# Expert phase: where the tensor engine makes up its tail-row semaphore counts for items without a tail

A Trainium2 kernel in raw Bass, reviewed for correctness before it was run.

## The reference

~~~python
import math
import jax, jax.numpy as jnp
from jax import lax
import numpy as np
D_MODEL = 1024
BATCH = 1
SEQ = 1024
DEPTH = 1
DEC_BATCH = 8
DEC_SEQ = 4
PAST_LEN = 8192
PAGE_SIZE = 128
D_A = D_MODEL // 2
H_A = 4
DK = D_A // H_A
DV = D_A // H_A
D_B = D_MODEL - D_A
POOL_WINDOWS = (2, 4, 8, 16)
POOL_GROUP = D_B // len(POOL_WINDOWS)
POOL_HIST = max(POOL_WINDOWS) - 1
D_MIX = D_A + D_B
D_IN = 4 * D_A + D_B
CHUNK = 64
N_EXPERTS = 32
TOP_K = 4
D_FF = 1024
SWIGLU_LIMIT = 7.0
SWIGLU_ALPHA = 1.702
EPS = 1e-6
kernel_name = "hymba_hgrn2_pool_moe_adaln_step"
def rmsnorm(x, w):
    xf = x.astype(jnp.float32)
    y = xf * lax.rsqrt(jnp.mean(xf * xf, axis=-1, keepdims=True) + EPS) * w.astype(jnp.float32)
    return y.astype(x.dtype)
def hgrn2_mix(q, f_pre, i, g, lb, head_norm, S0):
    f32 = jnp.float32
    Bn, T, _ = q.shape
    f = lb.astype(f32) + (1.0 - lb.astype(f32)) * jax.nn.sigmoid(f_pre.astype(f32))
    logf = jnp.log(f)
    k = 1.0 - f
    qa = jax.nn.silu(q.astype(f32))
    def heads(a):
        return a.reshape(Bn, T, H_A, -1).transpose(0, 2, 1, 3)
    qh, kh, gh, vh = heads(qa), heads(k), heads(logf), heads(i.astype(f32))
    C = min(CHUNK, T)
    n = -(-T // C)
    pad = n * C - T
    def chunks(a):
        a = jnp.pad(a, ((0, 0), (0, 0), (0, pad), (0, 0)))
        return a.reshape(Bn, H_A, n, C, a.shape[-1]).transpose(2, 0, 1, 3, 4)
    mask = jnp.tril(jnp.ones((C, C), dtype=bool))[:, :, None]
    def step(S, inp):
        qc, kc, vc, gc = inp
        b = jnp.cumsum(gc, axis=2)
        o_inter = jnp.einsum('bhtk,bhkv->bhtv', qc * jnp.exp(b), S)
        diff = b[:, :, :, None, :] - b[:, :, None, :, :]
        decay = jnp.exp(jnp.where(mask, diff, -jnp.inf))
        A = jnp.einsum('bhtk,bhsk,bhtsk->bhts', qc, kc, decay)
        o = o_inter + jnp.einsum('bhts,bhsv->bhtv', A, vc)
        b_last = b[:, :, -1:, :]
        S_new = jnp.exp(b_last[:, :, 0, :, None]) * S + jnp.einsum(
            'bhsk,bhsv->bhkv', kc * jnp.exp(b_last - b), vc)
        return S_new, o
    S, o = lax.scan(step, S0.astype(f32), (chunks(qh), chunks(kh), chunks(vh), chunks(gh)))
    o = o.transpose(1, 2, 0, 3, 4).reshape(Bn, H_A, n * C, DV)[:, :, :T]
    o = o * lax.rsqrt(jnp.mean(o * o, axis=-1, keepdims=True) + EPS) * head_norm.astype(f32)[None, :, None, :]
    o = o.transpose(0, 2, 1, 3).reshape(Bn, T, D_A) * jax.nn.silu(g.astype(f32))
    return o.astype(q.dtype), S
def pool_mix(v, hist, start, w_pool, pool_scale):
    f32 = jnp.float32
    T = v.shape[1]
    full = jnp.concatenate([hist.astype(v.dtype), v], axis=1)
    cs = jnp.pad(jnp.cumsum(full.astype(f32), axis=1), ((0, 0), (1, 0), (0, 0)))
    pos = start + jnp.arange(T) + 1
    outs = []
    for gi, w in enumerate(POOL_WINDOWS):
        ch = slice(gi * POOL_GROUP, (gi + 1) * POOL_GROUP)
        s = cs[:, POOL_HIST + 1:POOL_HIST + 1 + T, ch] - cs[:, POOL_HIST + 1 - w:POOL_HIST + 1 - w + T, ch]
        cnt = jnp.minimum(pos, w).astype(f32)[None, :, None]
        d = s / cnt - v[:, :, ch].astype(f32)
        outs.append(jnp.einsum('btc,cd->btd', d, w_pool[gi].astype(f32)))
    y = jnp.concatenate(outs, axis=-1) * pool_scale.astype(f32)
    return y.astype(v.dtype), full[:, -POOL_HIST:]
def moe(h, w_router, b_router, w_gu, b_gu, w_down, b_down):
    shp = h.shape
    hf = h.reshape(-1, shp[-1])
    n = hf.shape[0]
    logits = (hf @ w_router + b_router).astype(jnp.float32)
    top_val, top_idx = lax.top_k(logits, TOP_K)
    probs = jax.nn.softmax(top_val, axis=-1)
    flat_e = top_idx.reshape(-1)
    flat_tok = jnp.arange(n * TOP_K) // TOP_K
    order = jnp.argsort(flat_e)
    e_sorted = flat_e[order]
    tok_sorted = flat_tok[order]
    group_sizes = jnp.bincount(flat_e, length=N_EXPERTS).astype(jnp.int32)
    xs = hf[tok_sorted]
    gu = lax.ragged_dot(xs, w_gu, group_sizes) + b_gu[e_sorted]
    gate = jnp.minimum(gu[:, :D_FF], SWIGLU_LIMIT)
    up = jnp.clip(gu[:, D_FF:], -SWIGLU_LIMIT, SWIGLU_LIMIT)
    act = gate * jax.nn.sigmoid(SWIGLU_ALPHA * gate) * (up + 1.0)
    out = lax.ragged_dot(act.astype(w_down.dtype), w_down, group_sizes) + b_down[e_sorted]
    out = out * probs.reshape(-1)[order][:, None].astype(out.dtype)
    y = jax.ops.segment_sum(out, tok_sorted, num_segments=n)
    return y.reshape(shp).astype(h.dtype)
def layer(x, c, S0, hist, start, lb, w_ada, b_ada, norm1, norm2, w_in, hgrn_norm,
          w_pool, pool_scale, w_out, w_router, b_router, w_gu, b_gu, w_down, b_down):
    mod = (jax.nn.silu(c) @ w_ada + b_ada)[:, None, :]
    sh1, sc1, g1, sh2, sc2, g2 = jnp.split(mod, 6, axis=-1)
    h = rmsnorm(x, norm1) * (1 + sc1) + sh1
    u = h @ w_in
    q, f_pre, i, g, v = jnp.split(u, [D_A, 2 * D_A, 3 * D_A, 4 * D_A], axis=-1)
    o_a, S = hgrn2_mix(q, f_pre, i, g, lb, hgrn_norm, S0)
    o_b, new_hist = pool_mix(v, hist, start, w_pool, pool_scale)
    mix = jnp.concatenate([o_a, o_b], axis=-1) @ w_out
    x = x + g1 * mix
    h2 = rmsnorm(x, norm2) * (1 + sc2) + sh2
    x = x + g2 * moe(h2, w_router, b_router, w_gu, b_gu, w_down, b_down)
    return x, S, new_hist
def setup_inputs(seed: int = 0) -> dict:
    key = jax.random.key(seed)
    ks = jax.random.split(key, 24)
    f32 = jnp.float32
    nrm = lambda k, shp, s: jax.random.normal(k, shp, f32) * s
    return {
        "x_prompt": nrm(ks[0], (BATCH, SEQ, D_MODEL), 1.0),
        "x_sample": nrm(ks[1], (DEC_BATCH, DEC_SEQ, D_MODEL), 1.0),
        "state_hgrn": nrm(ks[2], (DEPTH, DEC_BATCH, H_A, DK, DV), 0.5),
        "state_pool": nrm(ks[3], (DEPTH, DEC_BATCH, POOL_HIST, D_B), 1.0),
        "c_prompt": nrm(ks[4], (BATCH, D_MODEL), 1.0),
        "c_sample": nrm(ks[5], (DEC_BATCH, D_MODEL), 1.0),
        "w_ada": nrm(ks[6], (DEPTH, D_MODEL, 6 * D_MODEL), 0.5 * D_MODEL ** -0.5),
        "b_ada": nrm(ks[7], (DEPTH, 6 * D_MODEL), 0.02),
        "norm1": 1.0 + nrm(ks[8], (DEPTH, D_MODEL), 0.02),
        "norm2": 1.0 + nrm(ks[9], (DEPTH, D_MODEL), 0.02),
        "w_in": nrm(ks[10], (DEPTH, D_MODEL, D_IN), D_MODEL ** -0.5),
        "lower_bounds": nrm(ks[11], (DEPTH + 1, D_A), 0.5),
        "hgrn_norm": 1.0 + nrm(ks[12], (DEPTH, H_A, DV), 0.02),
        "w_pool": nrm(ks[13], (DEPTH, len(POOL_WINDOWS), POOL_GROUP, POOL_GROUP), POOL_GROUP ** -0.5),
        "pool_scale": 1.0 + nrm(ks[14], (DEPTH, D_B), 0.1),
        "w_out": nrm(ks[15], (DEPTH, D_MIX, D_MODEL), D_MIX ** -0.5),
        "w_router": nrm(ks[16], (DEPTH, D_MODEL, N_EXPERTS), D_MODEL ** -0.5),
        "b_router": nrm(ks[17], (DEPTH, N_EXPERTS), 0.01),
        "w_gu": nrm(ks[18], (DEPTH, N_EXPERTS, D_MODEL, 2 * D_FF), D_MODEL ** -0.5),
        "b_gu": nrm(ks[19], (DEPTH, N_EXPERTS, 2 * D_FF), 0.02),
        "w_down": nrm(ks[20], (DEPTH, N_EXPERTS, D_FF, D_MODEL), D_FF ** -0.5),
        "b_down": nrm(ks[21], (DEPTH, N_EXPERTS, D_MODEL), 0.02),
        "final_norm": 1.0 + nrm(ks[22], (D_MODEL,), 0.02),
    }
def reference(x_prompt, x_sample, state_hgrn, state_pool, c_prompt, c_sample, w_ada, b_ada,
              norm1, norm2, w_in, lower_bounds, hgrn_norm, w_pool, pool_scale, w_out,
              w_router, b_router, w_gu, b_gu, w_down, b_down, final_norm):
    lbs = jnp.cumsum(jax.nn.softmax(lower_bounds.astype(jnp.float32), axis=0), axis=0)
    yp, ys = x_prompt, x_sample
    S0_prompt = jnp.zeros((x_prompt.shape[0], H_A, DK, DV), jnp.float32)
    hist_prompt = jnp.zeros((x_prompt.shape[0], POOL_HIST, D_B), x_prompt.dtype)
    Sp_l, Hp_l, Ss_l, Hs_l = [], [], [], []
    for l in range(DEPTH):
        params = (w_ada[l], b_ada[l], norm1[l], norm2[l], w_in[l], hgrn_norm[l], w_pool[l],
                  pool_scale[l], w_out[l], w_router[l], b_router[l], w_gu[l], b_gu[l],
                  w_down[l], b_down[l])
        yp, Sp, Hp = layer(yp, c_prompt, S0_prompt, hist_prompt, 0, lbs[l], *params)
        ys, Ss, Hs = layer(ys, c_sample, state_hgrn[l], state_pool[l], PAST_LEN, lbs[l], *params)
        Sp_l.append(Sp.astype(state_hgrn.dtype))
        Hp_l.append(Hp.astype(state_pool.dtype))
        Ss_l.append(Ss.astype(state_hgrn.dtype))
        Hs_l.append(Hs.astype(state_pool.dtype))
    y_prompt = rmsnorm(yp, final_norm)
    y_sample = rmsnorm(ys, final_norm)
    return (y_prompt, y_sample, jnp.stack(Sp_l), jnp.stack(Hp_l), jnp.stack(Ss_l), jnp.stack(Hs_l))
_drawn_inputs = setup_inputs
def setup_inputs(seed=0):
    import zlib
    import numpy as np
    out = dict(_drawn_inputs(seed))
    spreads = {}
    factors = {'norm1': 3.156,
     'norm2': 3.0,
     'hgrn_norm': 5.531,
     'b_router': 20.056,
     'b_gu': 8.0,
     'b_down': 42.403,
     'final_norm': 7.897}
    for name, (base, spread) in spreads.items():
        noise = np.random.default_rng([zlib.crc32(name.encode()), seed]).standard_normal(out[name].shape)
        drawn = base * np.exp(spread * noise) if base else spread * noise
        out[name] = __import__('jax').numpy.asarray(drawn.astype(out[name].dtype))
    for name, factor in factors.items():
        out[name] = (out[name] * factor).astype(out[name].dtype)
    return out
~~~

## The kernel before

This version failed with a semaphore race:

~~~text
SemaphoreRace: PE (I-2993) increments semaphore 134:moe_yt_mm from 2 to 3 and is not ordered after Activation (I-3810)'s wait for it >= 2, which can be met by PE (I-3506) (incremented it to 2) and also by this update: on hardware the wait may pass after either.
~~~

Parts that the change does not touch are left out, as marked.

~~~python
from contextlib import ExitStack
import concourse.bass as bass
from concourse import mybir
F32 = mybir.dt.float32
F32R = mybir.dt.float32r
I32 = mybir.dt.int32
U32 = mybir.dt.uint32
ALU = mybir.AluOpType
ACT = mybir.ActivationFunctionType
AX = mybir.AxisListType.X
P = 128
D = 1024
KT = D // P
H = 4
HW = H * P
D_IN = 4 * HW + HW
WINDOWS = (2, 4, 8, 16)
HIST = max(WINDOWS) - 1
NTOK = 1024
NB, TS = 8, 4
NS = NB * TS
TILES = NTOK // P
NT = NTOK + NS
NC = 1 + NB
MODS = 6
SH1, SC1, G1, SH2, SC2, G2 = range(MODS)
E = 32
TOPK = 4
FF = 1024
FT = FF // P
LIMIT = 7.0
ALPHA = 1.702
EPS = 1e-6
ITEM = P
TAIL = 32
REGION = -(-NT // ITEM) * ITEM
SLOTS = E * REGION
ITEMS = E + NT * TOPK // ITEM
IDLE = 2
BLOCKS = (1, 2, 4, 8, 16, 32, 64)
BLOCKS_S = (1, 2)
class Signals(dict):
# ... lines 43 to 45 left out
    def __missing__(self, name):
        self[name] = self.nc.alloc_semaphore(f"{self.phase}_{name}")
# ... lines 48 to 53 left out
def modulation(nc, a, scratch):
    NP = MODS * D // 512
    BUF = 3
    s = Signals(nc, "ada")
    with ExitStack() as ctx:
        def sb(name, shape, dt=F32):
            return ctx.enter_context(nc.sbuf_tensor(name, shape, dt))
# ... lines 61 to 68 left out
        pt = ctx.enter_context(nc.psum_tensor("pt", [P, 512], F32))
        pm = [ctx.enter_context(nc.psum_tensor(f"pm{j}", [P, 512], F32)) for j in range(BUF)]
# ... lines 71 to 95 left out
        def _(pe):
            for j in range(BUF):
                pe.sem_inc(s[f"w_free{j}"], 1)
            pe.wait_ge(s["ident"], 1)
            pe.wait_ge(s["c_silu"], 1)
# ... lines 101 to 123 left out
        def _(dve):
            for j in range(BUF):
                dve.sem_inc(s[f"mod_free{j}"], 1)
                dve.sem_inc(s[f"mod_out{j}"], 16)
            dve.wait_ge(s["c_sig"], 1)
            dve.tensor_tensor(sig[:, :], sig[:, :], c9[:, :], ALU.mult).then_inc(s["c_silu"], 1)
# ... lines 130 to 139 left out
def mixing(nc, a, scratch, out, keep):
    s = Signals(nc, "mix")
    with ExitStack() as ctx:
        def sb(name, shape, dt=F32):
            return ctx.enter_context(nc.sbuf_tensor(name, shape, dt))
# ... lines 145 to 177 left out
        A = sb("A", [P, HW])
        S = sb("S", [P, HW])
# ... lines 180 to 208 left out
        pA, pB, pQ, pF, pV, pI, pG, pW = (ctx.enter_context(nc.psum_tensor(n, [P, 512], F32))
                                          for n in ("pA", "pB", "pQ", "pF", "pV", "pI", "pG", "pW"))
        flat_in = w_in[:, :, :].rearrange("p k n -> p (k n)")
        NBH = NB * H
# ... lines 213 to 225 left out
        def _(sp):
# ... lines 227 to 243 left out
            def store(t):
# ... lines 245 to 248 left out
                sp.wait_ge(s["x1_out"], t * 16 + 16)
                sp.sem_inc(s["met"], 1)
            with sp.Fori(0, TILES - 1) as t:
                store(t)
# ... lines 253 to 286 left out
        def pe_tile(pe, t, T, G, blocks, sample):
# ... lines 288 to 302 left out
            for bank, first, name in ((pF, HW, "f_mm"), (pQ, 0, "q_mm"), (pV, 4 * HW, "v_mm")):
# ... lines 304 to 308 left out
                last.then_inc(s[name], 1)
                if name == "f_mm" and not first_tile(t):
                    pe_route(pe, t - 1, P)
            if not first_tile(t):
                pe.wait_ge(s["lg"], t)
            for bank, first, name in ((pI, 2 * HW, "i_mm"), (pG, 3 * HW, "g_mm")):
# ... lines 315 to 354 left out
            pe.wait_ge(s["lvl"], base + len(blocks) + 1)
            if not sample:
                pe.wait_ge(s["S"], done)
                for m in range(H):
# ... lines 359 to 365 left out
                last.then_inc(s["S_mm"], 1)
            else:
                pe.wait_ge(s["Qz"], 1)
                pe.wait_ge(s["s0_in"], 16)
# ... lines 370 to 378 left out
                for j in range(NB):
# ... lines 380 to 384 left out
                    last.then_inc(s["S_s_mm"], 1)
            if not sample:
                pooling()
            pe.wait_ge(s["o"], done)
# ... lines 389 to 394 left out
            for n, bank in enumerate((pW, pQ)):
# ... lines 396 to 398 left out
                last.then_inc(s["out_mm"], 1)
            if not first_tile(t):
                pe.wait_ge(s["rank_used"], t)
            for half, bank in enumerate((pA, pB)):
# ... lines 403 to 413 left out
        LV = len(BLOCKS) + 1
# ... lines 415 to 439 left out
        def act_tile(act, t, T, G, blocks, sample):
# ... lines 441 to 449 left out
            def gates():
                act.wait_ge(s["g_mm"], done)
                act.activation(gs[0:T, :], pG[0:T, :], ACT.Sigmoid).then_inc(s["sgg"], 1)
            act.wait_ge(s["x_in"], 16 * done if isinstance(t, int) else t * 16 + 16)
            act_norm(act, x[0:T, :], T, 0, done, "1")
            act.wait_ge(s["hT_ps"], 2 * t + 1)
            act.activation(hT[:, 0:4 * T], pA[:, 0:4 * T], ACT.Copy).then_inc(s["hT_lo"], 1)
            if not first_tile(t):
                act_route(act, t - 1, P)
            act.wait_ge(s["f_mm"], done)
            act.activation(sgf[:, 0:n], pF[:, 0:n], ACT.Sigmoid).then_inc(s["sgf"], 1)
            act.wait_ge(s["q_mm"], done)
            act.activation(sgq[:, 0:n], pQ[:, 0:n], ACT.Sigmoid).then_inc(s["sgq"], 1)
            if not sample:
                decays()
            act.wait_ge(s["v_mm"], done)
            if not sample:
                act.wait_ge(s["carried"], done)
                act.activation(vx[:, :, HIST:HIST + T], pV[:, 0:n].rearrange("p (h t) -> p h t", h=H), ACT.Copy).then_inc(s["vx"], 1)
# ... lines 469 to 489 left out
            act.activation(kT[0:T, :], pW[0:T, :], ACT.Copy).then_inc(s["kT"], 1)
            if not sample:
                gates()
            act.wait_ge(s["o_mm"], done)
# ... lines 494 to 526 left out
        def dve_route(dve, t, T):
# ... lines 528 to 530 left out
            dve.wait_ge(s["lg"], done)
            dve.sem_inc(s["met"], 1)
            dve.max(top[0:T, :], lg[0:T, :]).then_inc(s["top"], 1)
            dve.wait_ge(s["top"], done)
# ... lines 535 to 540 left out
            dve.wait_ge(s["rsum"], done)
            pr = probs[0:T, bass.ds(t, 1), :] if not isinstance(t, int) else probs[0:T, t:t + 1, :]
            dve.tensor_scalar(sm[0:T, 8:12], sm[0:T, 1:5], sm[0:T, 6:7], None, ALU.mult).then_inc(s["prob"], 1)
            dve.wait_ge(s["topf"], done)
# ... lines 545 to 551 left out
            dve.tensor_reduce(chosen[0:T, :], hot[0:T, :].rearrange("p (c e) -> p e c", c=TOPK), AX, ALU.add).then_inc(s["chosen"], 1)
            pd = pdense[0:T, bass.ds(t, 1), :] if not isinstance(t, int) else pdense[0:T, t:t + 1, :]
            dve.tensor_reduce(pos[0:T, :], hotp[0:T, :].rearrange("p (c e) -> p e c", c=TOPK), AX, ALU.add).then_inc(s["pd"], 1)
            dve.wait_ge(s["pd"], done)
# ... lines 556 to 566 left out
            dve.wait_ge(s["slotc_free"], done)
            en = entries[:, bass.ds(t, 1)] if not isinstance(t, int) else entries[:, t:t + 1]
            dve.tensor_copy(entry[:, :, :].rearrange("p c w -> p (c w)"), en.rearrange("p o c w -> p (o c w)"))
            dve.tensor_copy(slotc[0:T, :], slotf[0:T, :]).then_inc(s["slotc"], 1)
        def dve_tile(dve, t, T, G, blocks, sample):
# ... lines 572 to 577 left out
            dve.wait_ge(s["r1"], done)
            if not sample:
                dve.wait_ge(s["h2_out"], t * 16 + 16)
            for half in range(2):
# ... lines 582 to 586 left out
            dve.tensor_copy(hT[:, 4 * T:8 * T], pB[:, 0:4 * T]).then_inc(s["hT_hi"], 1)
            if not first_tile(t):
                dve_route(dve, t - 1, P)
            dve.wait_ge(s["sgf"], done)
# ... lines 591 to 595 left out
            dve.wait_ge(s["lf"], done)
            rmask = reset_s if sample else reset
            dve.tensor_tensor_scan(b[:, 0:n], rmask[:, 0:n], lf[:, 0:n], 0.0, ALU.mult, ALU.add).then_inc(s["b"], 1)
            dve.wait_ge(s["b"], done)
# ... lines 600 to 604 left out
            def take(i):
                dve.wait_ge(s["lvl_mm"], base + i + 1)
                if i:
                    dve.wait_ge(s["lvl"], base + i)
                dve.sem_inc(s["met"], 1)
                mask = ident if i == 0 else masks[i - 1]
                dve.copy_predicated(A[0:T, 0:n].rearrange("p (h t) -> p h t", h=H),
                                    mask[0:T, 0:T].bitcast(I32).unsqueeze(1).broadcast_to([T, H, T]),
                                    (pQ if i == 0 else lvl_ps[i % 2])[0:T, 0:n].rearrange("p (h t) -> p h t", h=H)).then_inc(s["lvl"], 1)
            for i, B in enumerate(blocks):
                if i >= 2:
# ... lines 616 to 625 left out
            take(len(blocks))
            if not sample:
                gates()
                dve.wait_ge(s["S_mm"], done)
# ... lines 630 to 669 left out
        def _(dve):
            dve.sem_inc(s["h2_out"], 16)
            dve.sem_inc(s["slotc_free"], 1)
            dve.wait_ge(s["cnt"], 1)
            dve.reciprocal(icnt[:, :, :], icnt[:, :, :]).then_inc(s["icnt_r"], 1)
# ... lines 675 to 698 left out
            M = ITEMS + 1
# ... lines 700 to 743 left out
        def pool_route(pool, t, T):
            done = t + 1
            pool.wait_ge(s["slotc"], done)
            pool.sem_inc(s["met"], 1)
            for c in range(TOPK):
                pool.indirect_dma_start(scratch["slots"][:, :], bass.IndirectOffsetOnAxis(ap=slotc[0:T, c:c + 1], axis=0),
                                        entry[0:T, c, :], None).then_inc(s["listed"], 16)
        def pool_listed(pool, t):
            pool.wait_ge(s["listed"], 64 * t + 64)
            pool.sem_inc(s["slotc_free"], 1)
        def pool_tile(pool, t, T, G, blocks, sample):
            done = t + 1
            n = H * T
            if not first_tile(t):
                pool_route(pool, t - 1, P)
            pool.wait_ge(s["f"], done)
            pool.sem_inc(s["met"], 1)
            pool.tensor_scalar(k[:, 0:n], f[:, 0:n], -1.0, 1.0, ALU.mult, ALU.add).then_inc(s["k"], 1)
            pool.wait_ge(s["q"], done)
# ... lines 763 to 775 left out
            pool.wait_ge(s["vx"], done)
            nb, tt = (NB, TS) if sample else (1, P)
            src = vxs if sample else vx[:, :, :].unsqueeze(2)
            bufs = (pw1, pw2)
            groups = []
            width = HIST + tt
            cur = src
            for g, w in enumerate(WINDOWS):
                sh = w // 2
                nw = width - sh
                dst = bufs[g % 2][:, 0:(H - g) * nb * nw].rearrange("p (h b t) -> p h b t", b=nb, t=nw)
                c = cur if g == 0 else cur[:, 1:]
                if g:
                    pool.wait_ge(s["win"], 4 * t + g)
# ... lines 790 to 796 left out
            pool.tensor_tensor(pw1[:, 0:n].rearrange("p (h b t) -> p h b t", h=H, b=nb), wd[:, 0:n].rearrange("p (h b t) -> p h b t", h=H, b=nb),
                               src[:, :, :, HIST:HIST + tt], ALU.subtract).then_inc(s["pool_d"], 1)
            if not sample:
                pool.wait_ge(s["pool_d"], done)
                pool.sem_inc(s["met"], 1)
                for g, w in enumerate(WINDOWS):
                    last = pool.memset(icnt[:, g, :], 1.0 / w)
# ... lines 804 to 807 left out
            if sample:
# ... lines 809 to 819 left out
                last.then_inc(s["Vz"], 1)
            if not first_tile(t):
                pool_listed(pool, t - 1)
        @block.gpsimd
        def _(pool):
# ... lines 825 to 875 left out
            pool.engine_nop().then_inc(s["consts"], 1)
            pool.sem_inc(s["carried"], 1)
            def prompt_tile(t):
                pool_tile(pool, t, P, P, BLOCKS, False)
# ... lines 880 to 887 left out
def experts(nc, a, scratch):
    s = Signals(nc, "moe")
    GRAINS, RING = 2 * KT, 8
    ORDER = [(kt, b) for kt in range(4) for b in range(2)] + [(kt, b) for b in range(2) for kt in range(4, KT)]
    FREED = [2 * kt + 3 if kt < 4 else ORDER.index((kt, 1)) + 1 for kt in range(KT)]
    TAILED = {2: (0,), 4: (1,), 6: (2,), 8: (3, 4), 9: (5,), 10: (6,), 11: (7,)}
    W = FF // 4
    DN = KT // 2
    with ExitStack() as ctx:
        def sb(name, shape, dt=F32):
            return ctx.enter_context(nc.sbuf_tensor(name, shape, dt))
        def ps(name):
            return ctx.enter_context(nc.psum_tensor(name, [P, 512], F32))
# ... lines 901 to 946 left out
        @block.sync
        def _(sp):
            sp.dma_start(table[:, :], scratch["table"].rearrange("i c -> (i c)").unsqueeze(0)).then_inc(s["table"], 16)
            for half in range(2):
                sp.dma_start(raw[KT + DN - 1][half * E:(half + 1) * E, :, :].rearrange("e u n -> e (u n)"), a["b_gu"][0]).then_inc(s["b_in"], 16)
            sp.wait_ge(s["table"], 16)
            def load(e, c):
                if c < KT:
                    dst, src = raw[c][:, :, :].rearrange("p u n -> p (u n)"), gu_view[bass.ds(e, 1), c].rearrange("o p n -> (o p) n")
                else:
                    dst, src = raw[c][:, :, :], dn_view[bass.ds(e, 1), :, 2 * (c - KT):2 * (c - KT) + 2, :].rearrange("o p k n -> (o p) k n")
                sp.dma_start(dst, src).then_inc(s[f"raw{c}"], 16)
            e0 = field(sp, 0, 1, E - 1)
            for c in range(KT + DN):
                if c == KT + DN - 1:
                    sp.wait_ge(s["bgu"], 1)
                load(e0, c)
            def reload(i, e_next, c):
                if c < KT:
                    sp.wait_ge(s["gu_done"], i * GRAINS + FREED[c])
                elif c < KT + DN - 1:
                    sp.wait_ge(s["dn_done"], i * (DN - 1) + c - KT + 1)
                else:
                    sp.wait_ge(s["y_mm1"], i + 1)
                load(e_next, c)
            def item(i):
                e_next = field(sp, i + 1, 1, E - 1)
                for c in range(RING // 2):
                    reload(i, e_next, c)
                with sp.If(field(sp, i + 1, 0, IDLE) < IDLE):
                    for c in range(RING // 2, KT + DN):
                        reload(i, e_next, c)
            each_item(sp, item)
        @block.gpsimd
        def _(pool):
            pool.memset(identm[:, :], 0.0).then_inc(s["ident0"], 1)
            pool.wait_ge(s["ident0"], 1)
            pool.affine_select(out=identm[:, :], in_=identm[:, :], compare_op=ALU.not_equal, fill=1.0,
                               base=0, pattern=[[-1, P]], channel_multiplier=1).then_inc(s["ident"], 1)
            pool.wait_ge(s["table"], 16)
            def load_slots(item):
                first = field(pool, item, 2, SLOTS - ITEM - TAIL)
                pool.dma_start(idx[:, :], scratch["slots"][bass.ds(first, P), :]).then_inc(s["idx"], 16)
                pool.dma_start(idx_t[:, :], scratch["slots"][bass.ds(first + P, TAIL), :]).then_inc(s["idx"], 16)
            def gather(item):
                pool.wait_ge(s["idx"], item * 32 + 32)
                pool.sem_inc(s["met"], 1)
                pool.indirect_dma_start(xg[:, :], None, scratch["h2"][:, :],
                                        bass.IndirectOffsetOnAxis(ap=idx[:, 0:1], axis=0)).then_inc(s["xg"], 16)
                pool.indirect_dma_start(xg_t[:, :], None, scratch["h2"][:, :],
                                        bass.IndirectOffsetOnAxis(ap=idx_t[:, 0:1], axis=0)).then_inc(s["xg_t"], 16)
            load_slots(0)
            gather(0)
            pool.dma_start(dest[:, :], scratch["slots"][0:P, :]).then_inc(s["y_out"], 32)
            def item(i, tail):
                pool.wait_ge(s["y_out"], i * 32 + 32)
                pool.wait_ge(s["xg"], i * 16 + 16)
                pool.wait_ge(s["xg_t"], i * 16 + 16)
                pool.sem_inc(s["met"], 1)
                pool.tensor_copy(dest[:, :], idx[:, :])
                pool.tensor_copy(dest_t[:, :], idx_t[:, :]).then_inc(s["dest"], 1)
                pool.wait_ge(s["dest"], i + 1)
                load_slots(i + 1)
                pool.wait_ge(s["x_ps"], i * 2 + 2)
                pool.wait_ge(s["xt_ps"], i + 1)
                gather(i + 1)
                if tail:
                    pool.wait_ge(s["y_t"], i + 2)
                    pool.sem_inc(s["met"], 1)
                    pool.indirect_dma_start(scratch["y"][:, :], bass.IndirectOffsetOnAxis(ap=dest_t[:, 1:2], axis=0),
                                            act1[0:TAIL, :], None, bounds_check=NT * TOPK - 1, oob_is_err=False).then_inc(s["y_out"], 16)
                pool.wait_ge(s["y0"], i + 2)
                pool.wait_ge(s["y1"], i + 2)
                pool.sem_inc(s["met"], 1)
                pool.indirect_dma_start(scratch["y"][:, :], bass.IndirectOffsetOnAxis(ap=dest[:, 1:2], axis=0),
                                        y[:, :], None, bounds_check=NT * TOPK - 1, oob_is_err=False).then_inc(s["y_out"], 16 if tail else 32)
                with pool.If(field(pool, i + 1, 0, IDLE) == IDLE):
                    pool.wait_ge(s["y_out"], i * 32 + 64)
                    pool.wait_ge(s["xg"], i * 16 + 32)
                    pool.wait_ge(s["xg_t"], i * 16 + 32)
                    pool.sem_inc(s["met"], 1)
            per_class(pool, item)
        @block.tensor
        def _(pe):
            def transpose_rows(item, half):
                if half == 0:
                    pe.wait_ge(s["xg"], item * 16 + 16)
                else:
                    pe.wait_ge(s["xlo"], item * 2 + 1)
                for c in range(4):
                    last = pe.transpose(pt[1][:, c * P:(c + 1) * P], xg[:, (half * 4 + c) * P:(half * 4 + c + 1) * P], identm[:, :])
                last.then_inc(s["x_ps"], 1)
            def transpose_act(i, b):
                pe.wait_ge(s["act"], i * 2 + b + 1)
                for c in range(4):
                    last = pe.transpose(pt[0][:, c * P:(c + 1) * P], act1[:, (b * 4 + c) * P:(b * 4 + c + 1) * P], identm[:, :])
                last.then_inc(s["aT_ps"], 1)
            def down(i, kt, n):
                return pe.matmul(py[n][:, :], aT[:, kt, :], raw[KT + kt // 2][:, kt % 2, n * 512:(n + 1) * 512],
                                 start=(kt == 0), stop=(kt == KT - 1))
            def tail_rows(i):
                pe.wait_ge(s["xg_t"], i * 16 + 16)
                pe.sem_inc(s["met"], 1)
                for kt in range(KT):
                    last = pe.transpose(py[1][:, kt * TAIL:(kt + 1) * TAIL], xg_t[:, kt * P:(kt + 1) * P], identm[0:TAIL, 0:TAIL])
                last.then_inc(s["xt_ps"], 1)
            def tail_bias():
                for g in range(4):
                    pe.matmul(py[0][g * TAIL:(g + 1) * TAIL, :], sel[:, 0:TAIL].bitcast(F32),
                              bgu[:, :].rearrange("e (u n) -> e u n", u=2)[:, :, g * W:(g + 1) * W].bitcast(F32), start=True, stop=False)
            def tail_up(kt):
                for g in range(4):
                    last = pe.matmul(py[0][g * TAIL:(g + 1) * TAIL, :], xs_t[:, kt, :], raw[kt][:, :, g * W:(g + 1) * W],
                                     start=False, stop=(kt == KT - 1))
                return last
            def tail_act(i):
                pe.wait_ge(s["act_t"], i + 1)
                for c in range(2):
                    last = pe.transpose(pg[0][0][:, c * P:(c + 1) * P], act_t[:, c * P:(c + 1) * P], identm[:, :])
                last.then_inc(s["aTt_ps"], 1)
            def tail_down(kt):
                g, c = kt // 2, kt % 2
                for n in range(4):
                    last = pe.matmul(pg[1][0][n * TAIL:(n + 1) * TAIL, 0:W], aT_t[:, c, g * TAIL:(g + 1) * TAIL],
                                     raw[KT + g][:, c, n * W:(n + 1) * W], start=(kt == 0), stop=(kt == KT - 1))
                return last
            def item(i, tail):
                if tail:
                    pe.wait_ge(s["y1"], i + 1)
                    tail_rows(i)
                else:
                    for name in ("xt_ps", "gt_mm", "aTt_ps", "yt_mm"):
                        pe.sem_inc(s[name], 1)
                for q, (kt, b) in enumerate(ORDER):
                    if kt == 0:
                        if b == 0:
                            pe.wait_ge(s["sel"], i + 1)
                            pe.wait_ge(s["xlo"], i * 2 + 2)
                        pe.wait_ge(s["up"], i * 2 + 1 + b)
                        if b == 0:
                            pe.wait_ge(s["y_t"], i + 1)
                        for u in range(2):
                            pe.matmul(pg[u][b][:, :], sel[:, :], bgu[:, u * FF + b * 512:u * FF + (b + 1) * 512], start=True, stop=False)
                    pe.wait_ge(s["lo"], i * GRAINS + q + 1)
                    wh, wl = hi[q % RING], lo[q % RING]
                    if tail and q == 2:
                        pe.wait_ge(s["xt"], i + 1)
                        pe.wait_ge(s["y0"], i + 1)
                        pe.sem_inc(s["met"], 1)
                        tail_bias()
                    if tail:
                        for k in TAILED.get(q, ()):
                            last = tail_up(k)
                        if q == GRAINS - 5:
                            last.then_inc(s["gt_mm"], 1)
                    for u in range(2):
                        pe.matmul(pg[u][b][:, :], xs[:, kt, 0, :], wh[:, u, :], start=False, stop=False)
                        pe.matmul(pg[u][b][:, :], xs[:, kt, 0, :], wl[:, u, :], start=False, stop=False)
                    for u in range(2):
                        last = pe.matmul(pg[u][b][:, :], xs[:, kt, 1, :], wh[:, u, :], start=False, stop=(kt == KT - 1))
                    last.then_inc(s["gu_done"], 1)
                transpose_act(i, 0)
                if tail:
                    tail_act(i)
                transpose_rows(i + 1, 0)
                pe.wait_ge(s["aT"], i * 2 + 1)
                pe.wait_ge(s["y0"], i + 1)
                pe.wait_ge(s["y1"], i + 1)
                for kt in range(KT - 2):
                    if kt % 2 == 0:
                        pe.wait_ge(s[f"raw{KT + kt // 2}"], i * 16 + 16)
                    if kt == 2:
                        transpose_act(i, 1)
                    if kt == 3:
                        transpose_rows(i + 1, 1)
                    if kt == 4:
                        pe.wait_ge(s["aT"], i * 2 + 2)
                    if tail:
                        if kt == 0:
                            pe.wait_ge(s["aT_t"], i + 1)
                        tail_down(kt)
                    for n in range(2):
                        last = down(i, kt, n)
                    if kt % 2:
                        last.then_inc(s["dn_done"], 1)
                pe.wait_ge(s[f"raw{KT + DN - 1}"], i * 16 + 16)
                if tail:
                    tail_down(KT - 2)
                    tail_down(KT - 1).then_inc(s["yt_mm"], 1)
                for n in range(2):
                    for kt in (KT - 2, KT - 1):
                        last = down(i, kt, n)
                    last.then_inc(s[f"y_mm{n}"], 1)
            pe.wait_ge(s["ident"], 1)
            pe.wait_ge(s["table"], 16)
            for half in range(2):
                transpose_rows(0, half)
            pe.wait_ge(s["bgu"], 1)
            per_class(pe, item)
        @block.scalar
        def _(act):
            def split_hi(i, q):
                kt, b = ORDER[q % GRAINS]
                act.wait_ge(s[f"raw{kt}"], (i + q // GRAINS) * 16 + 16)
                if q >= RING:
                    act.wait_ge(s["gu_done"], i * GRAINS + q - RING + 1)
                act.activation(hi[q % RING][:, :, :], grain(q), ACT.Copy).then_inc(s["hi"], 1)
            def rows_hi(item, half):
                act.wait_ge(s["x_ps"], item * 2 + half + 1)
                act.activation(xs[:, half * 4:half * 4 + 4, 0, :], pt[1][:, :].rearrange("p (k t) -> p k t", k=4), ACT.Copy).then_inc(s["xhi"], 1)
            def squash(i, b):
                act.wait_ge(s["gate"], i * 2 + b + 1)
                act.activation(sig[:, :], gate[:, :], ACT.Sigmoid, scale=ALPHA).then_inc(s["sig"], 1)
            def act_cols(i, b):
                act.wait_ge(s["aT_ps"], i * 2 + b + 1)
                act.activation(aT[:, b * 4:b * 4 + 4, :], pt[0][:, :].rearrange("p (k t) -> p k t", k=4), ACT.Copy).then_inc(s["aT"], 1)
            def item(i, tail):
                if tail:
                    act.wait_ge(s["xt_ps"], i + 1)
                    act.activation(xs_t[:, :, :], py[1][:, 0:KT * TAIL].rearrange("p (k t) -> p k t", k=KT), ACT.Copy).then_inc(s["xt"], 1)
                else:
                    for name in ("xt", "sig_t", "aT_t", "y_t"):
                        act.sem_inc(s[name], 1)
                for q in range(RING, GRAINS):
                    split_hi(i, q)
                if tail:
                    act.wait_ge(s["gate_t"], i + 1)
                    act.activation(sig[:, 0:W], gate[:, 0:W], ACT.Sigmoid, scale=ALPHA).then_inc(s["sig_t"], 1)
                squash(i, 0)
                for q in range(3):
                    split_hi(i, GRAINS + q)
                act_cols(i, 0)
                if tail:
                    act.wait_ge(s["aTt_ps"], i + 1)
                    act.activation(aT_t, pg[0][0][:, 0:2 * P].rearrange("p (c t) -> p c t", c=2), ACT.Copy).then_inc(s["aT_t"], 1)
                squash(i, 1)
                rows_hi(i + 1, 0)
                split_hi(i, GRAINS + 3)
                act_cols(i, 1)
                rows_hi(i + 1, 1)
                for q in range(4, RING):
                    split_hi(i, GRAINS + q)
                if tail:
                    act.wait_ge(s["yt_mm"], i + 1)
                    for n in range(4):
                        last = act.activation(act1[0:TAIL, n * W:(n + 1) * W], pg[1][0][n * TAIL:(n + 1) * TAIL, 0:W], ACT.Copy)
                    last.then_inc(s["y_t"], 1)
                act.wait_ge(s["y_mm0"], i + 1)
                act.wait_ge(s["y_out"], i * 32 + 32)
                act.activation(y[:, 0:512], py[0][:, :], ACT.Copy).then_inc(s["y0"], 1)
            act.sem_inc(s["y0"], 1)
            act.sem_inc(s["y_t"], 1)
            act.wait_ge(s["b_in"], 32)
            act.activation(bgu[:, :], raw[KT + DN - 1][0:2 * E, :, :].rearrange("e u n -> e (u n)"), ACT.Copy).then_inc(s["bgu_hi"], 1)
            act.wait_ge(s["table"], 16)
            for half in range(2):
                rows_hi(0, half)
            for q in range(RING):
                split_hi(0, q)
            per_class(act, item)
        @block.vector
        def _(dve):
            def split_lo(i, q):
                dve.wait_ge(s["hi"], i * GRAINS + q + 1)
                dve.tensor_tensor(lo[q % RING][:, :, :], grain(q), hi[q % RING][:, :, :].bitcast(F32), ALU.subtract).then_inc(s["lo"], 1)
            def rows_lo(item, half):
                dve.wait_ge(s["xhi"], item * 2 + half + 1)
                dve.tensor_tensor(xs[:, half * 4:half * 4 + 4, 1, :], pt[1][:, :].rearrange("p (k t) -> p k t", k=4),
                                  xs[:, half * 4:half * 4 + 4, 0, :].bitcast(F32), ALU.subtract).then_inc(s["xlo"], 1)
            def swiglu(i, b):
                dve.wait_ge(s["gu_done"], i * GRAINS + (GRAINS - 4 if b == 0 else GRAINS))
                if b:
                    dve.wait_ge(s["act"], i * 2 + 1)
                else:
                    dve.wait_ge(s["act_t"], i + 1)
                    dve.wait_ge(s["y_out"], i * 32 + 32)
# ... lines 1223 to 1230 left out
            def swiglu_tail(i):
                dve.wait_ge(s["gt_mm"], i + 1)
                dve.tensor_scalar(gate[:, 0:W], py[0][:, 0:W], LIMIT, None, ALU.min).then_inc(s["gate_t"], 1)
                dve.tensor_scalar(up[:, 0:W], py[0][:, W:2 * W], -LIMIT, LIMIT, ALU.max, ALU.min).then_inc(s["up_t"], 1)
# ... lines 1235 to 1240 left out
            def select(item):
                e = field(dve, item, 1, E - 1)
                dve.tensor_copy(sel[:, :].unsqueeze(1), eye[:, bass.ds(e, 1)].unsqueeze(2).broadcast_to([2 * E, 1, P])).then_inc(s["sel"], 1)
            def item(i, tail):
                for q in range(RING, GRAINS):
                    split_lo(i, q)
                if tail:
                    swiglu_tail(i)
                else:
                    for name in ("gate_t", "up_t", "glu_t", "act_t"):
                        dve.sem_inc(s[name], 1)
                swiglu(i, 0)
                for q in range(2):
# ... lines 1254 to 1264 left out
                dve.tensor_copy(y[:, 512:1024], py[1][:, :]).then_inc(s["y1"], 1)
            dve.sem_inc(s["y1"], 1)
            dve.sem_inc(s["up"], 2)
            dve.wait_ge(s["ident"], 1)
            for half in range(2):
# ... lines 1270 to 1282 left out
def combination(nc, a, scratch, out, keep):
    with ExitStack() as ctx:
        def sb(name, shape, dt=F32):
            return ctx.enter_context(nc.sbuf_tensor(name, shape, dt))
# ... lines 1287 to 1297 left out
        ppT = [ctx.enter_context(nc.psum_tensor(f"ppT{j}", [P, 512], F32)) for j in range(2)]
        pb = [[ctx.enter_context(nc.psum_tensor(f"pb{j}{c}", [P, 512], F32)) for c in range(2)] for j in range(2)]
        block = ctx.enter_context(nc.Block())
        PAIRS = TILES // 2
# ... lines 1302 to 1306 left out
        def all_tiles_lagged(eng, first, second):
            def each(part, i, u, sample=False):
                part(i, u, NS if sample else P, TILES if sample else i * 2 + u, sample)
            each(first, 0, 0)
            with eng.Fori(0, PAIRS - 1) as i:
# ... lines 1312 to 1320 left out
        def pick(ap, t, T):
            return ap[0:T, t:t + 1, :] if isinstance(t, int) else ap[0:T, bass.ds(t, 1), :]
        @block.sync
        def _(sp):
# ... lines 1325 to 1329 left out
            def tile(i, u, T, t, sample):
                sp.wait_ge(s[f"sum{u}"], i + 1)
                rows = scratch["y"].rearrange("(t c) d -> t (c d)", c=TOPK)
                sp.dma_start(yk[u][0:T, :, :].rearrange("p c d -> p (c d)"), rows[NTOK:NT, :] if sample else rows[bass.ds(t * P, P), :]).then_inc(s[f"yk{u}"], 16)
                src = scratch["x1"][NTOK:NT, :] if sample else scratch["x1"][bass.ds(t * P, P), :]
                sp.dma_start(x1[u][0:T, :], src).then_inc(s[f"x1{u}"], 16)
            all_tiles(sp, tile)
        @block.gpsimd
        def _(pool):
            for u in range(2):
                pool.sem_inc(s[f"sum{u}"], 1)
            def tile(i, u, T, t, sample):
                g = gate2_s if sample else gate2
                pool.wait_ge(s["rows"], 16 * (NB + 3))
                pool.wait_ge(s[f"weighed{u}"], i + 1)
# ... lines 1345 to 1361 left out
        def _(act):
            for u in range(2):
                act.sem_inc(s[f"out{u}"], 16)
            def tile(i, u, T, t, sample):
                act.wait_ge(s[f"pT_ps{u}"], i + 1)
                act.activation(pT[u][:, 0:T], ppT[u][0:E, 0:T], ACT.Copy).then_inc(s[f"pT{u}"], 1)
            def norm(i, u, T, t, sample):
# ... lines 1369 to 1373 left out
                act.wait_ge(s[f"res{u}"], i + 1)
                dst = out["y_s"].rearrange("b t d -> (b t) d") if sample else out["y_p"][0, bass.ds(t * P, P), :]
                act.dma_start(dst, res[u][0:T, :]).then_inc(s[f"out{u}"], 16)
            all_tiles_lagged(act, tile, norm)
# ... lines 1378 to 1380 left out
        def _(dve):
            dve.memset(eps[:, :], EPS).then_inc(s["epsc"], 1)
            dve.wait_ge(s["rows"], 16 * (NB + 3))
            def tile(i, u, T, t, sample):
# ... lines 1385 to 1393 left out
                for c in range(1, TOPK):
                    dve.wait_ge(s[f"part{u}"], i * (TOPK - 1) + c)
                    last = dve.scalar_tensor_tensor(out=acc[u][0:T, :], in0=yk[u][0:T, c, :], scalar=pr[u][0:T, c:c + 1],
                                                    in1=acc[u][0:T, :], op0=ALU.mult, op1=ALU.add)
                    last.then_inc(s[f"part{u}" if c < TOPK - 1 else f"weighed{u}"], 1)
            def norm(i, u, T, t, sample):
                dve.wait_ge(s[f"root{u}"], i + 1)
# ... lines 1401 to 1406 left out
def build(nc, a, out):
    def dram(name, shape, dt=F32):
        return nc.dram_tensor(name, shape, dt, kind="Internal").ap()
# ... lines 1410 to 1417 left out
    with ExitStack() as ctx:
        keep = {
            "probs": ctx.enter_context(nc.sbuf_tensor("probs", [P, TILES + 1, TOPK], F32)),
            "pdense": ctx.enter_context(nc.sbuf_tensor("pdense", [P, TILES + 1, E], F32)),
            "ident": ctx.enter_context(nc.sbuf_tensor("ident", [P, P], F32)),
# ... lines 1423 to 1427 left out
OUTPUTS = {
# ... lines 1429 to 1431 left out
def kernel(**inputs):
# ... lines 1433 to 1437 left out
    for name, value in inputs.items():
        arrays["in_" + name] = np.ascontiguousarray(value)
        a[name] = nc.dram_tensor("in_" + name, arrays["in_" + name].shape, F32, kind="ExternalInput").ap()
    out = {name: nc.dram_tensor("out_" + name, shape, F32, kind="ExternalOutput").ap() for name, shape in OUTPUTS.items()}
# ... lines 1442 to 1445 left out
~~~

## The change

An item of the expert phase may carry 32 extra tail rows. Items without a tail still advance the tail semaphores, so that every engine can wait for counts derived from the item index. The change moves the tensor engine's four make-up increments from the start of the item to a point behind its waits for `sel`, `xlo`, `up` and `y_t`. By then the scalar engine has finished with the previous item's `yt_mm`, so the make-up increment to `yt_mm` follows the wait it used to race with.

~~~diff
--- before.py
+++ after.py
@@ -1073,19 +1073,19 @@
             def item(i, tail):
                 if tail:
                     pe.wait_ge(s["y1"], i + 1)
                     tail_rows(i)
-                else:
-                    for name in ("xt_ps", "gt_mm", "aTt_ps", "yt_mm"):
-                        pe.sem_inc(s[name], 1)
                 for q, (kt, b) in enumerate(ORDER):
                     if kt == 0:
                         if b == 0:
                             pe.wait_ge(s["sel"], i + 1)
                             pe.wait_ge(s["xlo"], i * 2 + 2)
                         pe.wait_ge(s["up"], i * 2 + 1 + b)
                         if b == 0:
                             pe.wait_ge(s["y_t"], i + 1)
+                            if not tail:
+                                for name in ("xt_ps", "gt_mm", "aTt_ps", "yt_mm"):
+                                    pe.sem_inc(s[name], 1)
                         for u in range(2):
                             pe.matmul(pg[u][b][:, :], sel[:, :], bgu[:, u * FF + b * 512:u * FF + (b + 1) * 512], start=True, stop=False)
                     pe.wait_ge(s["lo"], i * GRAINS + q + 1)
                     wh, wl = hi[q % RING], lo[q % RING]
~~~

## The check

The check is the build for the chip, then a run in the instruction-level simulator with its race detector on. The run must end, and the outputs must be finite and agree with the reference within bounds. The ways it can end:

A. it passes
B. a data race: two accesses to the same memory (SBUF, PSUM or DRAM) that nothing orders, a PSUM bank conflict among them
C. a semaphore race: a wait that different increments can meet, or an increment or clear that is not ordered with a wait and can change what the wait sees
D. deadlock or hang: instructions wait on each other for ever, whether the build finds the cycle, the simulator stops, or the run times out
E. NaN or inf turns up in an output or on the way
F. wrong values: finite, but they differ from the reference by more than the check allows
G. a read of memory that was never written or still holds another tile's data, or an access out of bounds
H. the build refuses the kernel: no space, an operand or instruction that the hardware rules do not allow, or a check of the builder such as low-precision accumulation
I. the chip stops the program with an error

## The review, before the run

**The reported race.** In a tail item, `tail_down(KT - 1).then_inc(s["yt_mm"], 1)` counts when a matmul completes. In the next item without a tail, `pe.sem_inc` counts from the sequencer. The Trainium skill, "PSUM — Partial Sum Buffer", says the sequencer waits only for earlier instructions to be dispatched, not completed. The make-up count could therefore stand in for the matmul's count.

With the change, PE passes `pe.wait_ge(s["y_t"], i + 1)` first. `y_t` starts at 1, so this needs ACT's increment from item i-1. In a tail item ACT makes that increment after its own wait for `yt_mm >= i`. That closes `yt_mm`.

**The other three PE counts.**
- `xt_ps`, Pool's wait in item i-1: it precedes `gather(i)`, and PE's `xlo >= 2i+2` depends on that gather. Safe.
- `xt_ps`, ACT's wait: PE's wait for `xt` at `q == 2` covers it. Safe.
- `gt_mm`: DVE waits in `swiglu_tail` before it produces `act`, and `transpose_act` waits for `act`. Safe.
- `aTt_ps`: PE waits for `aT_t` at `kt == 0` of the down pass. Safe.

**Deadlock.** In an item without a tail, only Pool waits for one of the moved counts, `pool.wait_ge(s["xt_ps"], i + 1)`. PE's four waits ahead of it concern results of item i-1 or the gather already issued for item i. None needs Pool to get past that wait, so no cycle appears. Each count still rises by exactly one per item on both branches.

**DVE's make-up counts** (`gate_t`, `up_t`, `glu_t`, `act_t`). They follow `split_lo(i, q)` for q >= 8. That needs `hi`, which needs `gu_done` of the same item, so PE's earlier `act_t` wait is over. `gate_t` is closed by DVE's later use of ACT's sigmoid. These look ordered.

**ACT's make-up counts** (`xt`, `sig_t`, `aT_t`, `y_t`). They are issued at once at the top of an item without a tail. `xt`, `sig_t` and `aT_t` are closed by progress in the previous item. `y_t` is not.

Take item 1 as a tail and item 2 without one, the sequence the earlier message shows.
- `y_t` is 2 when item 1 begins.
- ACT's tail copy `last.then_inc(s["y_t"], 1)` takes it to 3 on completion.
- ACT then waits for `y_mm0 >= 2` and `y_out >= 64`, and copies `y`.
- In item 2 it runs `act.sem_inc(s[name], 1)` for `y_t`, 3 to 4, with no further wait.

Two waits want `y_t >= 3`: Pool's `pool.wait_ge(s["y_t"], i + 2)` in item 1 and PE's `pe.wait_ge(s["y_t"], i + 1)` in item 2.

Neither wait is known to have passed when ACT reaches the increment. `y_out >= 64` is met by the initial 32 plus item 0's scatter, so it says nothing about Pool's tail scatter in item 1. `y_mm0` comes from PE matmuls that do not depend on item 1's `y_t`. The copy's completion is not ordered before the sequencer's increment either.

This has the same shape as the reported race. The make-up count could release Pool's scatter of `act1[0:TAIL, :]` before the copy has landed. The earlier run would meet PE's version first, because PE reaches item 2 before ACT has its `y_mm0`.

**Elsewhere.** Shapes, banks, operands and arithmetic are unchanged. `per_class` is not shown, but the old error on PE suggests that it does not drain an engine between items.

**Least trust:** ACT's early increment of `y_t` in the branch without a tail.

Chances: A 11%, B 4%, C 78%, D 3%, E 0.5%, F 2%, G 0.5%, H 0.5%, I 0.5%.

Forecast: C

## The result

The version failed with a semaphore race.

~~~text
SemaphoreRace: Activation (I-3570) increments semaphore 130:moe_y_t from 3 to 4 and is not ordered after Pool (I-2911)'s wait for it >= 3, which can be met by Activation (I-3813) (incremented it to 3) and also by this update: on hardware the wait may pass after either.
~~~

## The repair

A later version passed the same check. Against the failing version:

~~~diff
--- before.py
+++ after.py
@@ -1158,23 +1158,23 @@
                 act.wait_ge(s["gate"], i * 2 + b + 1)
                 act.activation(sig[:, :], gate[:, :], ACT.Sigmoid, scale=ALPHA).then_inc(s["sig"], 1)
             def act_cols(i, b):
                 act.wait_ge(s["aT_ps"], i * 2 + b + 1)
                 act.activation(aT[:, b * 4:b * 4 + 4, :], pt[0][:, :].rearrange("p (k t) -> p k t", k=4), ACT.Copy).then_inc(s["aT"], 1)
             def item(i, tail):
                 if tail:
                     act.wait_ge(s["xt_ps"], i + 1)
                     act.activation(xs_t[:, :, :], py[1][:, 0:KT * TAIL].rearrange("p (k t) -> p k t", k=KT), ACT.Copy).then_inc(s["xt"], 1)
-                else:
+                for q in range(RING, GRAINS):
+                    split_hi(i, q)
+                if not tail:
                     for name in ("xt", "sig_t", "aT_t", "y_t"):
                         act.sem_inc(s[name], 1)
-                for q in range(RING, GRAINS):
-                    split_hi(i, q)
                 if tail:
                     act.wait_ge(s["gate_t"], i + 1)
                     act.activation(sig[:, 0:W], gate[:, 0:W], ACT.Sigmoid, scale=ALPHA).then_inc(s["sig_t"], 1)
                 squash(i, 0)
                 for q in range(3):
                     split_hi(i, GRAINS + q)
                 act_cols(i, 0)
                 if tail:
                     act.wait_ge(s["aTt_ps"], i + 1)
~~~

## Why

The fault lies in the scalar engine's branch for items without a tail. The failing version runs this at the very top of the item, with no wait of its own:

- `for name in ("xt", "sig_t", "aT_t", "y_t"):`
- `act.sem_inc(s[name], 1)`

Counting `y_t` gives the trips. It starts at 1 from `act.sem_inc(s["y_t"], 1)` and rises by one per item on either branch. It is therefore 2 after item 0, 3 after item 1 and 4 after item 2. The message's increment from 3 to 4 belongs to item 2.

The Pool wait for at least 3 is `pool.wait_ge(s["y_t"], i + 2)` with i = 1. That line exists only in the tail branch, so item 1 is a tail item. Its increment to 3 is `last.then_inc(s["y_t"], 1)` on the last copy into `act1`. The increment to 4 fits the bare make-up increment of an item 2 without a tail, which is the line the repair moves.

Between those two increments ACT passes `act.wait_ge(s["y_mm0"], i + 1)` and `act.wait_ge(s["y_out"], i * 32 + 32)`.

- `y_mm0` at 2 comes from PE's down matmuls of item 1, which do not need that item's `y_t`.
- `y_out` at 64 is the initial 32 plus item 0's scatters. Pool's tail scatter of item 1 is not in it.

So nothing shows ACT that Pool has passed its wait. Nothing shows that the copy has completed either. The make-up increment could be the one that takes `y_t` to 3, and that is what the tool reports.

The change under review cured the race reported before it. PE's increments now follow `pe.wait_ge(s["y_t"], i + 1)`, and the `yt_mm` message is gone. The same kind of make-up increment on ACT was left as it was.

The repair puts ACT's make-up increments behind `for q in range(RING, GRAINS): split_hi(i, q)`. In item 2 the first of these calls waits for `gu_done` at 2·16 + 1 = 33. That count needs a PE matmul of item 2, and PE issues it only after its own wait for `y_t` at 3. Before ACT's make-up increment, only the copy's increment can bring `y_t` to 3. The move to 4 therefore comes after the copy has landed.

Among the lines shown, none makes ACT wait for Pool's scatter of item 1 before the make-up increment. The repair works by fixing the order of the two increments: Pool's wait can now be met only once the copy is done. PE's own wait is closed as well. This is a cure, because whichever value Pool sees, `act1` holds the tail rows. The later overwriting of `act1` in item 2 is held by `dve.wait_ge(s["y_out"], i * 32 + 32)`, which needs 96.

`xt`, `sig_t` and `aT_t` move along with `y_t`. The `xt` and `aT_t` waits are already behind PE's progress in item 1. The line that waits for `sig_t` is left out.

The evidence does not settle these points:

- whether moving `y_t` alone would pass (not run);
- whether the tool would have reported PE's wait next;
- what `per_class` puts between items, since it is left out.

## On a chip

Harm is possible on a chip: if the make-up increment lands before the tail copy completes, Pool may scatter old `act1` rows into `scratch["y"]`, and PE may write `pg[1][0]` while ACT still reads it. This rests on the code and on the Trainium skill, "PSUM — Partial Sum Buffer", by which a sequencer-only instruction waits for earlier engine work to be dispatched, not completed. How often ACT's sequencer would run that far ahead is not shown, and nothing goes wrong when the copy lands first.

## The review in hindsight

The review was right in letter, semaphore and place. The deciding step was to take the three make-up lists engine by engine and ask of each name which wait of the previous item could still be open. For `y_t` it worked out that "`y_out >= 64` is met by the initial 32 plus item 0's scatter, so it says nothing about Pool's tail scatter in item 1". It named Pool's wait for 3 and the increment from 3 to 4 exactly as the tool did.

One sentence claims more than was checked: "PE reaches item 2 before ACT has its `y_mm0`". `y_mm0` is raised when PE's matmul completes, with two more matmuls behind it, and no line settles which engine's increment comes first. The forecast did not rest on it.

The review asked mainly whether the waits had passed. It also noted that the copy's completion was not ordered before the increment, and that second condition is the one the repair removes.

## What to carry to other kernels

When a branch bumps semaphores to make up for skipped work, check every name in every engine's list against the waits of the previous trip, and not only the name the checker reported first. A `sem_inc` on the same engine after a `then_inc` on an engine instruction is not ordered behind that instruction's completion by program order alone. Check that the make-up increment stands behind a wait that proves the earlier increment has landed, as in the passing version through `gu_done`, and that what the late waiter reads is still protected from overwriting.
